# A change to a kernel

A Trainium2 kernel in Tile. Each change is traced through the code before it is run; then its result is given, and at the end why.

## The inputs

From the reference program:

~~~python
D_MODEL = 1024
BATCH = 1
SEQ = 1024
DEPTH = 1
DEC_BATCH = 1
DEC_SEQ = 1024
PAST_LEN = 128
HEAD_DIM = 64
N_HEADS = 8
N_KV = 2
GROUP = N_HEADS // N_KV
ATT_WIDTH = N_HEADS * HEAD_DIM
KV_WIDTH = N_KV * HEAD_DIM
GM_HEADS = 8
GM_HD = 64
GM_WIDTH = GM_HEADS * GM_HD
MIX_WIDTH = ATT_WIDTH + GM_WIDTH
IN_WIDTH = ATT_WIDTH + 2 * KV_WIDTH + 2 * GM_WIDTH
BLK = 128
WINDOW = 128
CHUNK = 128
N_BUCKETS = 32
MAX_DIST = 128
D_FF = int(math.ceil(8 * D_MODEL / 3 / 256) * 256)
EPS = 1e-6
NEG = -1e30
kernel_name = "hymba_style_window_gqa_gmlp_encoder"
_drawn_inputs = setup_inputs
def setup_inputs(seed: int = 0) -> dict:
    key = jax.random.key(seed)
    ks = jax.random.split(key, 20)
    f = jnp.float32
    nrm = lambda k, shape, s: jax.random.normal(k, shape, f) * s
    L = DEPTH
    return {
        "x_prompt": nrm(ks[0], (BATCH, SEQ, D_MODEL), 1.0),
        "x_sample": nrm(ks[1], (DEC_BATCH, DEC_SEQ, D_MODEL), 1.0),
        "rel_bias_table": nrm(ks[2], (N_BUCKETS, N_HEADS), 0.5),
        "norm1": 1.0 + nrm(ks[3], (L, D_MODEL), 0.05),
        "w_in": nrm(ks[4], (L, D_MODEL, IN_WIDTH), D_MODEL ** -0.5),
        "q_gain": 1.0 + nrm(ks[5], (L, HEAD_DIM), 0.05),
        "k_gain": 1.0 + nrm(ks[6], (L, HEAD_DIM), 0.05),
        "sink": nrm(ks[7], (L, N_HEADS), 0.5),
        "v_gain": 1.0 + nrm(ks[8], (L, GM_WIDTH), 0.05),
        "w_s": nrm(ks[9], (L, GM_HEADS, CHUNK, CHUNK), CHUNK ** -0.5),
        "b_s": 1.0 + nrm(ks[10], (L, GM_HEADS, CHUNK), 0.1),
        "attn_out_gain": 1.0 + nrm(ks[11], (L, ATT_WIDTH), 0.05),
        "gmlp_out_gain": 1.0 + nrm(ks[12], (L, GM_WIDTH), 0.05),
        "w_o": nrm(ks[13], (L, MIX_WIDTH, D_MODEL), MIX_WIDTH ** -0.5),
        "norm2": 1.0 + nrm(ks[14], (L, D_MODEL), 0.05),
        "w_gate": nrm(ks[15], (L, D_MODEL, D_FF), D_MODEL ** -0.5),
        "w_up": nrm(ks[16], (L, D_MODEL, D_FF), D_MODEL ** -0.5),
        "w_down": nrm(ks[17], (L, D_FF, D_MODEL), D_FF ** -0.5),
    }
def setup_inputs(seed=0):
    import zlib
    import numpy as np
    out = dict(_drawn_inputs(seed))
    spreads = {}
    factors = {'sink': 64.0, 'v_gain': 3.129, 'b_s': 3.565}
    for name, (base, spread) in spreads.items():
        noise = np.random.default_rng([zlib.crc32(name.encode()), seed]).standard_normal(out[name].shape)
        drawn = base * np.exp(spread * noise) if base else spread * noise
        out[name] = __import__('jax').numpy.asarray(drawn.astype(out[name].dtype))
    for name, factor in factors.items():
        out[name] = (out[name] * factor).astype(out[name].dtype)
    return out
~~~

## The kernel

This version passes the check below. Parts that the changes do not touch are left out, as marked.

~~~python
import math
from contextlib import ExitStack
import concourse.bass as bass
import concourse.tile as tile
from concourse import mybir
from concourse.masks import make_identity
from concourse._compat import with_exitstack
F32 = mybir.dt.float32
F32R = mybir.dt.float32r
F16 = mybir.dt.float16
AF = mybir.ActivationFunctionType
ALU = mybir.AluOpType
AX = mybir.AxisListType
P = 128
D = 1024
KD = D // P
NT = 16
TS = 8
NH = 8
NKV = 2
HD = 64
AW = 512
GW = 512
# ... lines 24 to 28 left out
GROUP = 4
# ... lines 30 to 44 left out
def plan_order(steps):
    seen = {}
    keys = []
    for n, (fn, _) in enumerate(steps):
        i = seen[fn.__name__] = seen.get(fn.__name__, -1) + 1
        keys.append((WHEN[fn.__name__][i] if WHEN else 0, n))
    return [n for _, n in sorted(keys)]
@with_exitstack
def kernel_body(
    ctx: ExitStack,
    tc: tile.TileContext,
    xn: bass.AP,
    xT: bass.AP,
    w_in: bass.AP,
    w_o: bass.AP,
    wg: bass.AP,
    wu: bass.AP,
    wd: bass.AP,
# ... lines 63 to 68 stand in the diff
):
    nc = tc.nc
    cp = ctx.enter_context(tc.tile_pool(name="cp", bufs=1))
    sm = ctx.enter_context(tc.tile_pool(name="sm", bufs=4))
    big = ctx.enter_context(tc.tile_pool(name="big", bufs=4))
    k4p = ctx.enter_context(tc.tile_pool(name="k4p", bufs=1))
# ... lines 75 to 81 stand in the diff
        return big.tile(list(shape), dt, tag="h16", name=name)
    def small(name, w, bufs=2, dt=F32):
        return sm.tile([P, w], dt, tag=f"s_{name}", name=name, bufs=bufs)
    def mm(name, shape):
        return psm.tile(list(shape), F32, tag="mm", name=name)
    def xx(name, shape):
        return psx.tile(list(shape), F32, tag="xx", name=name)
    def split_gain16(hi, lo, src, gain):
        nc.scalar.mul(hi, src, gain)
        nc.vector.scalar_tensor_tensor(lo, src, gain, hi, ALU.mult, ALU.subtract)
    load = nc.sync.dma_start
    store = nc.sync.dma_start
    ident = cp.tile([P, P], F32, name="ident")
    make_identity(nc, ident)
    nhalf = cp.tile([P, 16], F32, name="nhalf")
    nc.gpsimd.memset(nhalf, -0.5)
    pm = cp.tile([P, 2], F32, name="pm")
    nc.gpsimd.memset(pm[:, 0:1], -0.5)
    nc.gpsimd.memset(pm[:, 1:2], 0.5)
    onec = cp.tile([P, P], F32, name="onec")
    nc.gpsimd.memset(onec, 1.0)
    cst = cp.tile([P, 3 * KD + 2 * NH + 2], F32, name="cst")
    nc.sync.dma_start(cst, consts)
# ... lines 105 to 111 stand in the diff
    nc.vector.tensor_scalar(gsign, gprod, 0.0, -2.0, ALU.is_ge, ALU.mult)
    nc.vector.tensor_scalar_add(gsign, gsign, 1.0)
    nc.vector.tensor_mul(gprod, gprod, gsign)
    nc.vector.tensor_scalar_mul(gprod, gprod, -1.0 / math.sqrt(HD))
# ... lines 116 to 118 left out
    skc = cp.tile([P, NH], F32, name="skc")
    nc.vector.tensor_scalar(skc, sks, -1.0, SINK_CLAMP, ALU.mult, ALU.add)
    def rsqrt_mean(name, ms, w, eps, up=1.0):
        t = small(name + "_e", w)
        if up == 1.0:
            nc.vector.tensor_scalar_add(t, ms, eps)
        else:
            nc.vector.tensor_scalar(t, ms, eps, up**-2, ALU.add, ALU.mult)
        r = small(name + "_r", w)
        nc.gpsimd.tensor_tensor(r, t, nhalf[:, :w], ALU.pow)
        return r
    mix_a = [dr.tile([P, AW], F32, name=f"mix_a{t}") for t in range(NT)]
    xh_d = [dr.tile([P, 2, KD, P], F16, name=f"xh_d{t}") for t in range(NT)]
    gv_d = [dr.tile([P, GW], F32, name=f"gv_d{t}") for t in range(NT)]
# ... lines 133 to 139 stand in the diff
    rstd1 = [rstd_all[:, t : t + 1] for t in range(NT)]
    w_in_v = w_in.rearrange("(k p) c -> p k c", p=P)
    steps = []
    wq16 = h16("wq16", (P, 2, KD, 512), F16)
    misc = h16("misc", (P, 4096), F32)
    kv16 = misc[:, 0:2048].bitcast(F16).rearrange("p (z k c) -> p z k c", z=2, k=KD)
    ws16 = misc[:, 2048:3072].bitcast(F16).rearrange("p (z h c) -> p z h c", z=2, h=NH)
# ... lines 147 to 157 left out
    T = {}
# ... lines 159 to 161 left out
    def lazy(key, make):
        if key not in T:
            T[key] = make()
        return T[key]
    def tabs_rows():
        tabs = T["tabs"] = cp.tile([NKV * 16 + 1, NH], F32, name="tabs")
# ... lines 168 to 180 left out
    def warm_fill():
        T["warm"] = k4("S", "warm", (P, 512), F16)
        nc.vector.memset(T["warm"], 0.0)
    def warm_mm():
        ps = xx("ps_warm", [P, 512])
        for _ in range(8):
            nc.tensor.matmul(ps, T["warm"][:, 0:P], T["warm"], start=True, stop=True)
    def x0_load(k):
        xs = lazy(("xs0", k // 2), lambda: k4("XL", f"xs_s{k}", (P, 2, GROUP, P)))
        load(xs[:, k % 2], xT[0:GROUP, :, k, :].rearrange("t p j -> p t j"))
    def x0_hi(k):
        hi = lazy(("xh0", k // 2), lambda: k4("M", f"xh_s{k}", (P, 2, GROUP, P), F32R))
        nc.scalar.copy(hi[:, k % 2], T["xs0", k // 2][:, k % 2])
    def x0_lo(k):
        lo = lazy(("xl0", k // 2), lambda: k4("L", f"xl_s{k}", (P, 2, GROUP, P), F32R))
        hi = T["xh0", k // 2][:, k % 2]
        nc.vector.tensor_sub(lo[:, k % 2], T["xs0", k // 2][:, k % 2], hi.bitcast(F32))
    def wq_load(k):
        raw = lazy(("wqr", k // 2), lambda: k4("L", f"wqr{k}", (P, 2, AW)))
        load(raw[:, k % 2], w_in_v[:, k, 0:AW])
    def wq_raw(k):
        return T["wqr", k // 2][:, k % 2]
    def wq_hi(k):
        wt = T["wqt", k] = k4("S", f"wqt{k}", (P, 2, AW), F32R)
        nc.scalar.mul(wt[:, 0], wq_raw(k), g1s[:, k : k + 1])
# ... lines 206 to 301 left out
    def x16_mm(ps, x, w, ks):
        for k in ks:
            xh, xl = x[:, 0, k, :], x[:, 1, k, :]
# ... lines 305 to 349 left out
    def qkv_hi(k, kv):
        dst, src = (kv16, wkv_raw(k)) if kv else (wq16, wq_raw(k))
        nc.scalar.mul(dst[:, 0, k], src, g_of(S_QKV, k))
    def qkv_lo(k, kv):
        dst, src = (kv16, wkv_raw(k)) if kv else (wq16, wq_raw(k))
# ... lines 355 to 366 left out
    def g_load(z, n):
        src = w_in_v[:, 2 * n : 2 * n + 2, gc0[z] : gc0[z] + GW]
# ... lines 369 to 371 left out
        else:
            dst = g_block(z)[:, 2 * n + 2 : 2 * n + 4].rearrange("p k z c -> p k (z c)").bitcast(F32)
# ... lines 374 to 412 left out
    kT, vS, qT, live = {}, {}, {}, {}
# ... lines 414 to 422 left out
    def kv_mm(t, j):
# ... lines 424 to 429 left out
        for k in ks:
            xh, xl = x0(k, t)
# ... lines 432 to 437 left out
    def q_out(t):
        pq = pq0[t] if t < GROUP else T["pq", t]
        qk = qk_tile(t)
        dst = qk[:, 0:AW].rearrange("p (j v d) -> p v j d", v=NKV, d=HD)
        src = pq.rearrange("p (v j d) -> p v j d", v=NKV, d=HD)
# ... lines 443 to 469 left out
    def qk_sum(t):
        ss = T["ss", t] = small("qk_ss", 10)
# ... lines 472 to 483 left out
        nc.tensor.transpose(T["pk", t], T["qk", t][:, AW:640], ident)
# ... lines 485 to 487 left out
            nc.tensor.transpose(T["pt", t][:, j, :], T["qk", t][:, j * P : (j + 1) * P], ident)
# ... lines 489 to 497 left out
        nc.vector.scalar_tensor_tensor(k[:, 1, ks], T["pk", t], kg, k[:, 0, ks], ALU.mult, ALU.subtract)
# ... lines 499 to 506 left out
    def score_mm(t, hp):
        s = t // TS
        lo_b, nb, _ = band(t)
        W = nb * P
# ... lines 511 to 518 left out
    def score_out(t, hp, v):
        _, nb, off = band(t)
# ... lines 521 to 553 left out
    def p_hi(t, hp):
        W = band(t)[1] * P
        ph = T["ph", t, hp] = k4("M", f"ph{t}_{hp}", (P, 2, 2, W), F16)
        nc.scalar.copy(ph[:, 0], T["sc", t, hp][:, :, :W])
    def p_lo(t, hp):
        W = band(t)[1] * P
        ph = T["ph", t, hp]
        nc.vector.tensor_sub(ph[:, 1], T["sc", t, hp][:, :, :W], ph[:, 0])
    def p_turn(t, hp):
        W = band(t)[1] * P
        pT = T["pT", t, hp] = k4("L" if hp in (0, 3) else "M", f"pT{t}_{hp}", (P, 2, 2, W), F16)
        dst = pT.rearrange("p c j (b q) -> p (c j b) q", q=P)
        load(dst, T["ph", t, hp].rearrange("p c j w -> p (c j w)"), transpose=True)
    def pv_mm(t, hp, v):
        if ("po", t) not in T:
            T["po", t] = mm(f"po{t}", [P, NH, HD])
        lo_b, nb, _ = band(t)
# ... lines 571 to 689 left out
    def wo_gain_mm():
        T["psw"] = xx("ps_w", [P, KD])
        nc.tensor.matmul(T["psw"], onec, wss, start=True, stop=True)
    def wo_gain_add():
        tot = T["wtot"] = small("m", 1)
        nc.vector.tensor_reduce(tot, T["psw"], AX.X, ALU.add)
        nc.vector.tensor_scalar_add(tot, tot, 1e-37)
    def wo_gain_pow():
        r = T["wr"] = small("den", 1)
# ... lines 699 to 705 left out
    def wo_tiles(i):
        if i not in wo:
            wo[i] = [k4("M" if i < 4 else "L", f"wo{i}{c}", (P, 4, 512), F16) for c in "hl"]
        return wo[i]
    def wo_load(k, j):
        r = T["wraw", k, j] = k4("XN", f"wr{k + 4 * j}", (P, 2, 512))
        load(r, w_o[(k + 4 * j) * P : (k + 4 * j + 1) * P, :].rearrange("p (z d) -> p z d", z=2))
    def wo_mul(k, j):
        r = T["wraw", k, j]
        nc.scalar.mul(r, r, wgain[:, k + 4 * j : k + 4 * j + 1])
    def wo_block(k, i):
        return T["wraw", k, i // 2][:, i % 2]
    def wo_hi(k, i, b):
        nc.scalar.copy(wo_tiles(i)[0][:, k, :], wo_block(k, b))
# ... lines 720 to 722 left out
    def wo_sub(k, dst, a, b):
        nc.vector.tensor_sub(wo_block(k, dst), wo_block(k, a), wo_block(k, b))
    def wo6_load(z):
        st = T["wo6", z] = k4("XN", f"wq_{z}", (P, 2, 512))
        r0 = (4 + 2 * z) * P
        load(st, w_o[r0 : r0 + 2 * P, 512:D].rearrange("(k p) d -> p k d", p=P))
    def wo6_hi(k):
        nc.scalar.mul(wo_tiles(6)[0][:, k, :], T["wo6", k // 2][:, k % 2], wgain[:, 4 + k : 5 + k])
    def wo6_lo(k):
        w = wo_tiles(6)
        nc.vector.scalar_tensor_tensor(
            w[1][:, k, :], T["wo6", k // 2][:, k % 2], wgain[:, 4 + k : 5 + k], w[0][:, k, :], ALU.mult, ALU.subtract
        )
    EARLY = [(0, 0), (0, 1), (1, 0), (1, 1)]
    kss = cp.tile([P, 8], F32, name="kss")
    winvs, wsc = {}, {}
    n2r = cp.tile([P, 2], F32, name="n2_r")
    def norm_pair(name, total, mul, width=1):
        e = cp.tile([P, 2 * width], F32, name=name + "_e")
        r = cp.tile([P, 2 * width], F32, name=name + "_r")
        for j in range(2):
            nc.vector.tensor_scalar(e[:, j : j + 1], total, mul, 1e-37, ALU.mult, ALU.add)
        nc.gpsimd.tensor_tensor(r, e, pm, ALU.pow)
        return r
    def n2_sum():
        T["n2ss"] = small("m", 1)
        nc.scalar.activation(small("sums", KD), n2g, AF.Square, accum_out=T["n2ss"])
    def n2_mm():
        T["ps_n2"] = xx("ps_n2", [P, 1])
        nc.tensor.matmul(T["ps_n2"], onec, T["n2ss"], start=True, stop=True)
    def n2_add():
        e = T["n2e"] = small("den", 2)
        for j in range(2):
# ... lines 756 to 763 stand in the diff
        load(T["es", i], (wg, wu)[m][2 * p + i % 2].rearrange("p k c -> p (k c)"))
    def early_sum(i):
        nc.scalar.activation(T["es", i], T["es", i], AF.Square, accum_out=kss[:, i : i + 1])
    es_er = cp.tile([P, 2, 4], F32, name="es_er")
    for j, key in enumerate(EARLY):
        wsc[key], winvs[key] = es_er[:, 1, j : j + 1], es_er[:, 0, j : j + 1]
    def early_mm():
        T["ps_es"] = xx("ps_es", [P, 4, 2])
        nc.tensor.matmul(T["ps_es"], onec, kss, start=True, stop=True)
    def early_add():
        e = es_er[:, 0]
        nc.vector.tensor_reduce(e, T["ps_es"], AX.X, ALU.add)
        nc.vector.tensor_scalar(e, e, W_NORM**-2, 1e-37, ALU.mult, ALU.add)
    def early_pow():
        nc.gpsimd.tensor_tensor(es_er[:, 1], es_er[:, 0], nhalf[:, 0:4], ALU.pow)
    def early_out():
        e, r = es_er[:, 0], es_er[:, 1]
        nc.vector.tensor_mul(e, e, r)
        nc.vector.tensor_scalar_mul(e, e, n2r[:, 1:2])
    pairs = [(s * TS + q, s * TS + q + 4) for s in range(2) for q in range(4)]
    def mix_load(n, j, z):
        t = pairs[n][j]
        if ("mix", t) not in T:
            T["mix", t] = k4("XL", f"mix{t}")
        load(T["mix", t][:, z * 512 : (z + 1) * 512], (mix_a, mix_g)[z][t])
    def res_load(n, j):
        t = pairs[n][j]
        T["xr", t] = k4("XN", f"xr{t}")
        load(T["xr", t], xn[t])
    def mix_turn(n, j, z):
        t = pairs[n][j]
        pt = T["pm", n, 2 * j + z] = xx(f"pm{t}_{z}", [P, 4, P])
        for c in range(4):
            k = z * 4 + c
            nc.tensor.transpose(pt[:, c, :], T["mix", t][:, k * P : (k + 1) * P], ident)
    def o_sc(n):
        if ("osc", n) not in T:
            T["osc", n] = h16(f"sc{n}", (P, 8, 4, P), F32)
        return T["osc", n]
    def o_ops(n, i):
        if ("omo", n, i // 2) not in T:
            T["omo", n, i // 2] = k4("S", f"mo{n}_{i // 2}", (P, 2, 2, 4, P), F16)
        tl = T["omo", n, i // 2][:, i % 2]
        return tl[:, 0], tl[:, 1]
# ... lines 808 to 811 left out
    def mo_hi(n, i):
        nc.scalar.copy(o_ops(n, i)[0], o_src(n, i))
    def mo_lo(n, i):
        hi, lo = o_ops(n, i)
        nc.vector.tensor_sub(lo, o_src(n, i), hi)
    def mo_copy(n):
        nc.scalar.copy(o_sc(n)[:, 0], T["pm", n, 2])
    def mo_comb(n, c):
# ... lines 820 to 822 left out
        elif c == 2:
            nc.vector.tensor_sub(s2, s1, T["pm", n, 0])
        elif c == 3:
# ... lines 826 to 828 left out
    def o_product(n, i, part):
        bank = "abacdcd"[i]
        if i in (0, 1, 3, 4) and part == 0:
            T["w", n, bank] = mm(f"w{bank}{n}", [P, 512])
        ps, first, last = T["w", n, bank], i in (0, 1, 3, 4), True
        hi, lo = o_ops(n, i)
        for k in (2 * part, 2 * part + 1):
            wh, wl = wo[i][0][:, k, :], wo[i][1][:, k, :]
            more = dict(skip_group_check=not first)
            nc.tensor.matmul(ps, hi[:, k, :], wh, start=first and k == 0, stop=False, **more)
            nc.tensor.matmul(ps, hi[:, k, :], wl, start=False, stop=False, **more)
            nc.tensor.matmul(ps, lo[:, k, :], wh, start=False, stop=last and k == 3, **more)
    def o_flat(n, i):
        return o_sc(n)[:, i].rearrange("p a b -> p (a b)")
    def o_u2(n):
        nc.scalar.copy(o_flat(n, 5), T["w", n, "a"])
    def o_p7(n):
        nc.scalar.copy(o_flat(n, 6), T["w", n, "c"])
    def o_p5(n):
        nc.scalar.copy(o_flat(n, 7), T["w", n, "d"])
    def o_comb(n, c):
# ... lines 850 to 852 left out
        elif c == 1:
            nc.vector.tensor_add(p7, p7, u2)
        elif c == 2:
            nc.vector.tensor_add(o_flat(n, 0), T["w", n, "c"], u2)
        elif c == 3:
            nc.vector.tensor_add(p7, p7, p5)
        else:
            nc.vector.tensor_add(u2, T["w", n, "d"], u2)
    def o_done(n, j, z):
        x = T["xr", pairs[n][j]]
# ... lines 863 to 868 stand in the diff
        xs = T["x1", t] = k4("L", f"xs{t}")
        ms = T["ms1", t] = small("x_ms", 1)
        nc.scalar.activation(xs, T["xr", t], AF.Square, scale=1.0 / 32.0, accum_out=ms)
    def x1_eps(t):
# ... lines 873 to 959 stand in the diff
        p = visits[v][0]
        w = (wg, wu)[m]
        raws[key] = []
        for c in range(2):
            r = k4(tag or ("XL", "XN")[m], f"raw{v}_{m}_{c}", (P, KD, P))
            load(r, w[2 * p + c])
            raws[key].append(r)
    junk_e = []
    def square_sum(src, acc):
        if not junk_e:
            junk_e.append(k4("XN", "junk_e"))
        nc.scalar.activation(junk_e[0], src, AF.Square, accum_out=acc)
    def key_sum(key):
        ss = small("mx", 2)
        for c in range(2):
            square_sum(raws[key][c].rearrange("p k c -> p (k c)"), ss[:, c : c + 1])
        wsc[key] = ss
    def key_scale(key):
        p, m = key
        ss = wsc[key]
        ps = xx(f"pks{p}_{m}", [P, 2])
        nc.tensor.matmul(ps, onec, ss, start=True, stop=True)
        tot = small("m", 1)
        nc.vector.tensor_reduce(tot, ps, AX.X, ALU.add)
        e = small("den", 2)
        for j in range(2):
            nc.vector.tensor_scalar(e[:, j : j + 1], tot, W_NORM**-2, 1e-37, ALU.mult, ALU.add)
        r = small(("f", "sums")[m], 2)
        nc.gpsimd.tensor_tensor(r, e, pm, ALU.pow)
        iv = small(("rs", "v_ms")[m], 1)
        nc.vector.tensor_mul(iv, r[:, 1:2], n2r[:, 1:2])
        wsc[key], winvs[key] = r[:, 0:1], iv
    def raw_blocks(key):
        r0, r1 = raws[key]
        return r0[:, 0:4, :], r0[:, 4:8, :], r1[:, 0:4, :], r1[:, 4:8, :]
    def prep_comb(key, i, z):
        nm = "_".join(map(str, key))
        a11, a12, a21, a22 = raw_blocks(key)
        if (key, i // 2) not in ssum:
            ssum[key, i // 2] = k4("S", f"{('ss', 'st')[i // 2]}{nm}", (P, 2, 4, P))
        dst = ssum[key, i // 2]
        if i == 1 and z == 0:
            nc.vector.tensor_add(dst[:, 0], a21, a22)
        elif i == 1:
            nc.vector.tensor_sub(dst[:, 1], dst[:, 0], a11)
        elif z == 0:
            nc.vector.tensor_sub(dst[:, 0], a11, a21)
        else:
            nc.vector.tensor_sub(dst[:, 1], a12, ssum[key, 0][:, 1])
    def prep_src(key, i):
        a11, a12, _, a22 = raw_blocks(key)
# ... lines 1011 to 1013 left out
    def prep_hi(key, i):
        nm = "_".join(map(str, key))
        if (key, "t", i // 2) not in wops:
            wops[key, "t", i // 2] = k4("M", f"op{nm}_{i}", (P, 2, 2, 4, P), F16)
        op = wops[key, i] = wops[key, "t", i // 2][:, i % 2]
        nc.scalar.mul(op[:, 0], prep_src(key, i), wsc[key])
    def prep_lo(key, i):
        op = wops[key, i]
        nc.vector.scalar_tensor_tensor(op[:, 1], prep_src(key, i), wsc[key], op[:, 0], ALU.mult, ALU.subtract)
    def prep_op(key, i):
        if i in (1, 3):
            prep_comb(key, i, 0)
            prep_comb(key, i, 1)
        prep_hi(key, i)
        prep_lo(key, i)
    def product(key, s, i, ps, first, last):
        op = wops[key, i]
        th, tl = tops[s, i]
        for k in range(4):
            more = dict(skip_group_check=not first)
            nc.tensor.matmul(ps, op[:, 0, k, :], th[:, k, :], start=first and k == 0, stop=False, **more)
            nc.tensor.matmul(ps, op[:, 0, k, :], tl[:, k, :], start=False, stop=False, **more)
# ... lines 1036 to 1038 left out
    def last_step(i):
        for fn in last.get(i, ()):
            fn()
    asum = [cp.tile([P, 2 * NP], F32, name=f"asum{s}") for s in range(2)]
    wdss = cp.tile([P, NF], F32, name="wdss")
    def wd_sum(c):
# ... lines 1045 to 1072 stand in the diff
        key = (v, m)
        nm = f"{v}_{m}_{s}"
        bank = (mm, xx)[m]
        iv = winvs[key]
        if m == 0:
            gates[s, p] = [k4("S", f"g{s}_{p}_{c}", (P, 2, 512)) for c in range(2)]
        g0, g1 = gates[s, p]
        ua = k4("S", f"ua{nm}", (P, 2, 512))
        ub = k4("S", f"ub{nm}", (P, 2, 512))
        u2, p7, p5 = ua[:, 0], ub[:, 0], ub[:, 1]
        nxt = (v + 1, 0)
# ... lines 1084 to 1133 stand in the diff
            nc.vector.scalar_tensor_tensor(g, src, iv, g, ALU.mult, ALU.mult)
        out_ = gate if m == 0 else up
        pa = bank(f"pa{nm}", [P, 512])
        product(key, s, 0, pa, True, True)
        nc.scalar.copy(u2, pa)
# ... lines 1139 to 1148 left out
        nc.scalar.copy(p7, pc)
# ... lines 1150 to 1152 left out
        nc.scalar.copy(p5, pd)
# ... lines 1154 to 1166 left out
        if m == 1:
            del gates[s, p]
            for c, g in ((1, g1), (0, g0)):
                col = slice(2 * p + c, 2 * p + c + 1)
                square_sum(g.rearrange("p a b -> p (a b)"), asum[s][:, col])
            sa = k4("S", f"sa{s}_{p}", (P, 2, 512))
            sb = k4("S", f"sb{s}_{p}", (P, 2, 512))
# ... lines 1174 to 1178 left out
            for i, a in enumerate(acts):
                store(act_d[i][:, p, s, :], a)
    def add(fn, *args):
        steps.append((fn, args))
    def scale(j):
        for fn in (scale_mm, scale_add, scale_pow, scale_out):
            add(fn, j)
    def x_norm(t):
        for fn in (xn_load, xn_sum, xn_eps, xn_pow):
# ... lines 1188 to 1193 left out
        for fn in (x_hi, x_lo, x_turn, x_store):
# ... lines 1195 to 1199 left out
        for fn in (k_out, v_hi, v_lo, qk_sq, qk_sum, qk_pow, qk_scale, k_turn, q_turn, k_hi, k_lo, q_hi, q_lo):
            add(fn, t)
    def attention(t):
        for hp in range(4):
# ... lines 1204 to 1211 left out
        for fn in (sink_arg, sink_exp, inv_sum):
            add(fn, t)
        for hp in range(4):
            for v in range(NKV):
                add(pv_mm, t, hp, v)
        for fn in (o_out, o_sq, o_eps, o_pow, o_scale, o_store):
# ... lines 1218 to 1244 left out
        for fn in (x0_hi, x0_lo, wq_hi, wq_lo):
            add(fn, k)
        for part in range(3):
# ... lines 1248 to 1297 left out
    for fn in (ws_hi, ws_lo, vg_sum, vg_add, vg_pow, vg_out):
# ... lines 1299 to 1308 left out
    def wo_prep(k):
# ... lines 1310 to 1315 left out
        for dst, a, b in ((0, 1, 0), (1, 3, 1), (3, 3, 0), (2, 2, 3)):
            add(wo_sub, k, dst, a, b)
# ... lines 1318 to 1321 left out
        for fn in (gm_load, gm_y, gm_sq, gm_eps, gm_pow, gm_norm, gm_hi, gm_lo, gm_mm, gm_s):
# ... lines 1323 to 1327 left out
        for fn in (gu_out, gu_mul, gu_sq, gu_eps, gu_pow, gu_scale, gu_store):
# ... lines 1329 to 1336 left out
        if n in (6, 8, 10, 12):
            wo_prep((n - 6) // 2)
    for z in range(2):
        add(wo6_load, z)
# ... lines 1341 to 1347 stand in the diff
            for z in range(2):
                add(mix_load, n, j, z)
                add(mix_turn, n, j, z)
        for j in range(2):
            add(res_load, n, j)
        add(mo_copy, n)
        for i, c in ((0, None), (2, None), (5, 1), (3, 3), (4, None), (1, 2), (6, 4)):
            if c is not None:
                add(mo_comb, n, c)
# ... lines 1357 to 1382 stand in the diff
            for part in range(2):
                add(o_product, n, i, part)
            if i == 0:
                add(o_u2, n)
            elif i == 1:
                add(o_comb, n, 0)
            elif i == 2:
                add(o_done, n, 0, 0)
            elif i == 3:
                add(o_p7, n)
            elif i == 4:
                add(o_p5, n)
                add(o_comb, n, 1)
            elif i == 5:
# ... lines 1397 to 1401 left out
            else:
                add(o_comb, n, 4)
                add(o_done, n, 0, 1)
                x1_norm(t)
# ... lines 1406 to 1414 stand in the diff
    for fn in (early_mm, early_add, early_pow, early_out):
        add(fn)
    add(load_raw, (0, 0), "S")
    add(load_raw, (0, 1))
    for i in range(7):
        if i in (1, 3):
            add(prep_comb, (0, 0), i, 0)
            add(prep_comb, (0, 0), i, 1)
        add(prep_hi, (0, 0), i)
# ... lines 1424 to 1431 stand in the diff
    def all_sum(name, cols, mul):
        w = cols.shape[1]
        ps = xx(f"ps{name}", [P, w])
        nc.tensor.matmul(ps, onec, cols, start=True, stop=True)
        tot = cp.tile([P, 1], F32, name=name + "_t")
        nc.vector.tensor_reduce(tot, ps, AX.X, ALU.add)
        return norm_pair(name, tot, mul)
    wds = []
    blocks = [p for p, ss in visits if 1 in ss]
    def load_wd(p):
        if p < 4:
            if p % 2 == 0:
                wds.append(h16(f"wd{p}", (P, 2, 2, 2, 512), F32))
# ... lines 1445 to 1447 left out
        else:
            parts = [k4("L" if p < 10 else "M", f"wd{p}_{j}", (P, 2, 512)) for j in range(2)]
        for j in range(2):
            c = 2 * blocks[p] + j
            load(parts[j], wd[c * P : (c + 1) * P, :].rearrange("p (z d) -> p z d", z=2))
# ... lines 1453 to 1456 left out
    def act_scale(s):
        asc[s] = all_sum(f"asr{s}", asum[s], A_NORM**-2)
        dinv[s] = cp.tile([P, 1], F32, name=f"dinv{s}")
        nc.vector.tensor_mul(dinv[s], asc[s][:, 1:2], wdr[0][:, 1:2])
    def down_prep(i, p, late=None):
        st = k4("XL", f"as{i}_{p}", (P, 2, 512))
        load(st, act_d[i][:, blocks[p]])
        if i == 0:
            load_wd(p)
        x1, x2 = wblk[p][0][:, 0], wblk[p][0][:, 1]
        x3, x4 = wblk[p][1][:, 0], wblk[p][1][:, 1]
        a = k4("S", f"a{i}_{p}", (P, 2, 2, 512), F16)
        w = {0: x1, 2: x3, 3: x2, 5: x3, 4: x1, 6: x4}.get(i)
        if i == 1:
            wt = k4("M", f"wt{p}", (P, 512))
            w = wt
            nc.vector.tensor_sub(x1, x2, x1)
            nc.vector.tensor_sub(w, x4, x1)
            nc.vector.tensor_sub(x3, x3, w)
        elif i == 3:
            nc.vector.tensor_sub(w, x4, x2)
        wop = k4("M", f"wop{i}_{p}", (P, 2, 512), F16)
# ... lines 1479 to 1481 left out
        if late is None:
# ... lines 1483 to 1488 left out
    def down_mm(banks, group, first, last, more, which=(0, 1)):
        for b in range(8):
# ... lines 1491 to 1493 left out
            cs = slice(q * P, (q + 1) * P)
# ... lines 1495 to 1515 left out
    def y_load(i):
# ... lines 1517 to 1519 left out
        else:
            pairs = [k4("XN" if c < 3 else "S", f"y{i}_{c}", (P, 2, 512)) for c in range(4)]
# ... lines 1522 to 1533 left out
    for fn in late:
# ... lines 1535 to 1540 left out
    for n, (i, p) in enumerate(steps):
# ... lines 1542 to 1547 left out
        if p == 0 and not more:
            banks = [(mm, xx)[b // 4](f"pd{i}_{b}", [P, 512]) for b in range(8)]
        if n == len(steps) - 2:
            held = ops
        else:
            group = [held, ops] if n == len(steps) - 1 else [ops]
            down_mm(banks, group, p == 0 and not more, p == NP - 1, more)
        if i in corner and p == 2:
            ys = y_load(i)
        if i in (4, 5, 6) and p == 6:
            for b in range(8):
                src = (vb if i == 4 else ub)[:, b]
                nc.vector.scalar_tensor_tensor(ys[b], src, dinv[b // 4], ys[b], ALU.mult, ALU.add)
        if p < NP - 1:
            continue
        if i == 3:
            vb = h16("vb", (P, 8, 512), F32)
        for b in range(8):
            u, ps = ub[:, b], banks[b]
            if i == 0:
                nc.scalar.copy(u, ps)
            elif i == 1:
                nc.vector.tensor_add(u, ps, u)
            elif i == 3:
                nc.vector.tensor_add(vb[:, b], ps, u)
            else:
                t, sl = rows_of(b, i)
                nc.vector.scalar_tensor_tensor(ys[b], ps, dinv[b // 4], ys[b], ALU.mult, ALU.add)
                store(out[t][:, sl], ys[b])
_OUT_SHAPE = (NT, P, D)
# ... lines 1578 to 1593 left out
def _layout(inputs):
    import numpy as np
    a = {k: np.asarray(v) for k, v in inputs.items()}
    x = np.concatenate([a["x_prompt"], a["x_sample"]], axis=1).reshape(NT, P, D)
    xT = x.reshape(NT, P, KD, P).transpose(0, 3, 2, 1)
    def cols(w):
        return w[0].reshape(KD, P, NF, P).transpose(2, 1, 0, 3)
    def per_part(v):
        return v.reshape(-1, P).T
    both = [np.concatenate([a[k]] * 2, axis=1).reshape(P, 1) for k in ("q_gain", "k_gain")]
    sink = np.broadcast_to(a["sink"].reshape(1, NH), (P, NH))
    gains = np.concatenate([a["attn_out_gain"], a["gmlp_out_gain"]], axis=1)
    consts = [per_part(a["norm1"]), per_part(gains), per_part(a["norm2"]), sink, a["b_s"][0].T, *both]
    consts = np.concatenate(consts, axis=1)
    arrays = [
# ... lines 1609 to 1612 left out
        ("wg", cols(a["w_gate"])),
        ("wu", cols(a["w_up"])),
        ("wd", a["w_down"][0]),
# ... lines 1616 to 1621 stand in the diff
    return [(n, np.ascontiguousarray(v)) for n, v in arrays]
def kernel(**inputs):
    import concourse.bacc as _bacc
# ... lines 1625 to 1631 stand in the diff
        args.append(
            nc.dram_tensor(f"in_{name}_dram", a.shape, _mybir.dt.from_np(a.dtype), kind="ExternalInput").ap()
        )
# ... lines 1635 to 1638 left out
    y = r.results[0]["out_0_dram"].reshape(2, 1, TS * P, D)
    return y[0], y[1]
~~~

## The check

Each version is built for the chip and then run in the instruction-level simulator with its race detector on. The run must end, and the outputs must be finite and agree with the reference within bounds. A version can fail by a data race, a semaphore race, a deadlock, NaN or inf, wrong values, a read of memory that it has not written, or a refusal by the build. The simulator fills memory that was never written with NaN and refuses most reads of bytes that still belong to an earlier tile. Tile gives a tile its slot at its first write; tiles of one tag take their slots in the order in which the code first writes them, while other ready work may be reordered; a deadlock over slots is found when the kernel is built.

## Change 1, to the kernel above

~~~diff
--- before.py
+++ after.py
@@ -63,6 +63,7 @@
     wsT: bass.AP,
     consts: bass.AP,
     vg: bass.AP,
+    n2: bass.AP,
     tab: bass.AP,
     onehot: bass.AP,
     out: bass.AP,
@@ -75,7 +76,7 @@
     psm = ctx.enter_context(tc.tile_pool(name="psm", bufs=4, space=bass.MemoryType.PSUM))
     psx = ctx.enter_context(tc.tile_pool(name="psx", bufs=4, space=bass.MemoryType.PSUM))
     dr = ctx.enter_context(tc.tile_pool(name="dr", bufs=1, space=bass.MemoryType.DRAM))
-    slots = {"L": 12, "M": 8, "XL": 3, "XN": 3, "S": 9}
+    slots = {"L": 12, "M": 8, "XL": 5, "XN": 3, "S": 11}
     def k4(tag, name, shape=(P, D), dt=F32):
         return k4p.tile(list(shape), dt, tag=tag, name=name, bufs=slots[tag])
     def h16(name, shape=(P, KD, 512), dt=F32R):
@@ -105,7 +106,6 @@
     g1s, gos, n2g = (cst[:, n * KD : (n + 1) * KD] for n in range(3))
     sks, bss = (cst[:, 3 * KD + n * NH : 3 * KD + (n + 1) * NH] for n in range(2))
     qgs, kgs = (cst[:, 3 * KD + 2 * NH + n : 3 * KD + 2 * NH + n + 1] for n in range(2))
-    n2s = cp.tile([P, KD], F32, name="n2s")
     gains = cp.tile([P, 4], F32, name="gains")
     qg, kg, gprod, gsign = (gains[:, n : n + 1] for n in range(4))
     nc.vector.tensor_mul(gprod, qgs, kgs)
@@ -133,7 +133,7 @@
     gu_d = {t: dr.tile([P, GW], F32, name=f"gu_d{t}") for t in AHEAD}
     mix_g = [dr.tile([P, GW], F32, name=f"mix_g{t}") for t in range(NT)]
     x1_d = [dr.tile([P, D], F32, name=f"x1_d{t}") for t in range(NT)]
-    t_d = [[dr.tile([P, 4, 512], F32, name=f"t_d{s}_{i}") for i in range(7)] for s in range(2)]
+    nat_d = [[dr.tile([512, 2 - j // 3, 2, 512], F16, name=f"nat_d{s}_{j}") for j in range(4)] for s in range(1)]
     act_d = [dr.tile([P, NF // 2, 2, 512], F32, name=f"act_d{i}") for i in range(7)]
     row_d = dr.tile([NH, 512], F32, name="row_d")
     rstd_all = cp.tile([P, NT], F32, name="rstd_all")
@@ -756,8 +756,11 @@
             nc.vector.tensor_scalar(e[:, j : j + 1], T["ps_n2"], H_NORM**-2, 1e-37, ALU.mult, ALU.add)
     def n2_pow():
         nc.gpsimd.tensor_tensor(n2r, T["n2e"], pm, ALU.pow)
+    def n2_load():
+        T["n2row"] = k4("XL", "n2row")
+        nc.sync.dma_start(T["n2row"], n2.to_broadcast([P, D]))
     def n2_out():
-        nc.vector.tensor_scalar_mul(n2s, n2g, n2r[:, 0:1])
+        nc.vector.tensor_scalar_mul(T["n2row"], T["n2row"], n2r[:, 0:1])
     def early_load(i):
         p, m = EARLY[i // 2]
         T["es", i] = k4("XL", f"es{i}")
@@ -863,6 +866,7 @@
         src = {(0, 0): T["w", n, "a"], (1, 0): o_flat(n, 0), (1, 1): o_flat(n, 6), (0, 1): o_flat(n, 5)}[j, z]
         sl = slice(z * 512, (z + 1) * 512)
         nc.vector.scalar_tensor_tensor(x[:, sl], src, winv, x[:, sl], ALU.mult, ALU.add)
+    r1s = cp.tile([P, TS], F32, name="r1s")
     def x1_store(t):
         store(x1_d[t], T["xr", t])
     def x1_sq(t):
@@ -873,87 +877,104 @@
         e = T["e1", t] = small("x_e", 1)
         nc.vector.tensor_scalar_add(e, T["ms1", t], EPS)
     def x1_pow(t):
-        r = T["r1", t] = small("a_r", 1)
+        r = T["r1", t] = r1s[:, t - TS : t - TS + 1] if t >= TS else small("a_r", 1)
         nc.gpsimd.tensor_tensor(r, T["e1", t], nhalf[:, :1], ALU.pow)
     def x1_scale(t):
-        nc.scalar.mul(T["x1", t], T["xr", t], T["r1", t])
-    B11, T2, B21, T3, T1, T4, B22 = range(7)
-    def h2_turn(t, z):
-        pt = T["ph2", t, z] = xx(f"ph{t}_{z}", [P, 4, P])
-        for j in range(4):
-            k = z * 4 + j
-            nc.tensor.transpose(pt[:, j, :], T["x1", t][:, k * P : (k + 1) * P], ident)
-    def h2_out(t, z):
-        if ("hf", t) not in T:
-            T["hf", t] = k4("L", f"hf{t}", (P, KD, P))
-        for j in range(4):
-            k = z * 4 + j
-            nc.scalar.mul(T["hf", t][:, k, :], T["ph2", t, z][:, j, :], n2s[:, k : k + 1])
+        nc.vector.scalar_tensor_tensor(T["x1", t], T["xr", t], T["r1", t], T["n2row"], ALU.mult, ALU.mult)
     def h2_cs(t):
         s, i = divmod(t, TS)
         q = i % 4
         return s, slice(q * P, (q + 1) * P)
-    def h2_store(t, z):
+    def h2_block(t, i):
+        if i in (0, 2):
+            return T["x1", t][:, 256 * i : 256 * i + 512]
+        if i == 6:
+            return T["x1", t + 4][:, 512:D]
+        return T["hc", t, int(i == 3 or i == 5)][:, int(i in (1, 5))]
+    def h2_comb(t, c):
+        b11, b21 = (T["x1", t][:, 512 * z : 512 * z + 512] for z in range(2))
+        b12, b22 = (T["x1", t + 4][:, 512 * z : 512 * z + 512] for z in range(2))
+        dst = lazy(("hc", t, c // 2), lambda: k4("L", f"hc{t}_{c // 2}", (P, 2, 512)))[:, c % 2]
+        if c == 0:
+            nc.vector.tensor_sub(dst, b12, b11)
+        elif c == 1:
+            nc.vector.tensor_sub(dst, b22, T["hc", t, 0][:, 0])
+        elif c == 2:
+            nc.vector.tensor_sub(dst, b22, b12)
+        else:
+            nc.vector.tensor_sub(dst, b21, T["hc", t, 0][:, 1])
+    def h2_pack(t, j):
+        return lazy(("hp", t, j), lambda: k4("S", f"hp{t}_{j}", (P, 2, 2, 512), F16))
+    def h2_hi(t, i):
+        nc.scalar.copy(h2_pack(t, i // 2)[:, i % 2, 0], h2_block(t, i))
+    def h2_lo(t, i):
+        pk = h2_pack(t, i // 2)[:, i % 2]
+        nc.vector.tensor_sub(pk[:, 1], h2_block(t, i), pk[:, 0])
+    def h2_store(t, j):
         s, cs = h2_cs(t)
-        if t % TS < 4:
-            op = (B11, B21)[z]
-        else:
-            op = B22
-        store(t_d[s][op][:, :, cs], T["hf", t][:, 4 * z : 4 * z + 4, :])
-    def h2_comb(t, c):
-        def b(j, z):
-            return T["hf", t - 4 + 4 * j][:, 4 * z : 4 * z + 4, :]
-        dst = lazy(("ta", t, c // 2), lambda: k4("L", f"t{'ab'[c // 2]}{t}", (P, 2, 4, P)))[:, c % 2]
-        if c == 0:
-            nc.vector.tensor_sub(dst, b(1, 0), b(0, 0))
-        elif c == 1:
-            nc.vector.tensor_sub(dst, b(1, 1), T["ta", t, 0][:, 0])
-        elif c == 2:
-            nc.vector.tensor_sub(dst, b(1, 1), b(1, 0))
-        else:
-            nc.vector.tensor_sub(dst, b(0, 1), T["ta", t, 0][:, 1])
-    def h2_cstore(t, c):
-        s, cs = h2_cs(t)
-        store(t_d[s][(T1, T2, T3, T4)[c]][:, :, cs], T["ta", t, c // 2][:, c % 2])
-    tops = {}
-    top16 = {}
-    traw = {}
-    def top_load(s, i, z, tag="XL"):
-        traw[s, i, z] = k4(tag, f"tr{s}_{i}_{z}", (P, 2, 512))
-        load(traw[s, i, z], t_d[s][i][:, 2 * z : 2 * z + 2, :])
+        n = 1 if j == 3 else 2
+        store(nat_d[s][j][cs, 0:n], h2_pack(t, j)[:, 0:n])
+    tops, top16 = {}, {}
     def top_pair(s, i):
         if (s, i) not in tops:
             if i < 4:
-                if (s, i // 2) not in top16:
-                    top16[s, i // 2] = h16(f"top{s}_{i}", (P, 2, 2, 4, 512), F16)
-                tl = top16[s, i // 2][:, i % 2]
+                tl = lazy(("top16", s, i // 2), lambda: h16(f"top{s}_{i}", (P, 2, 2, 4, 512), F16))[:, i % 2]
                 tops[s, i] = (tl[:, 0], tl[:, 1])
             else:
                 tops[s, i] = tuple(k4("L", f"top{s}_{i}{c}", (P, 4, 512), F16) for c in "hl")
         return tops[s, i]
-    def top_hi(s, i, z):
-        nc.scalar.copy(top_pair(s, i)[0][:, 2 * z : 2 * z + 2, :], traw[s, i, z])
-    def top_lo(s, i, z):
-        hi, lo = top_pair(s, i)
-        zs = slice(2 * z, 2 * z + 2)
-        nc.vector.tensor_sub(lo[:, zs, :], traw[s, i, z], hi[:, zs, :])
-    def top_src(t, i):
-        if i in (0, 2):
-            return T["hf", t][:, 2 * i : 2 * i + 4, :]
-        return T["ta", t + 4, int(i == 3)][:, int(i == 1)]
-    def part_hi(t, i):
+    def h2_turn(t, j):
         s, cs = h2_cs(t)
-        nc.scalar.copy(top_pair(s, i)[0][:, :, cs], top_src(t, i))
-    def part_lo(t, i):
+        top_pair(s, 2 * j)
+        top_pair(s, 2 * j + 1)
+        dst = T["top16", s, j].rearrange("p i z k c -> p (i z k) c")[:, :, cs]
+        load(dst, h2_pack(t, j).rearrange("p i z d -> p (i z d)"), transpose=True)
+    def top_turn(s, i, z):
+        load(top_pair(s, i)[z], nat_d[s][i // 2][:, i % 2, z], transpose=True)
+    LATE = (0, 2, 6, 4, 3, 1, 5)
+    def late_load(t):
+        for u in (t, t + 4):
+            T["x1", u] = k4("XL", f"xl{u}")
+            load(T["x1", u], x1_d[u])
+    def late_block(t, i):
+        u, z = {0: (t, 0), 4: (t, 0), 2: (t, 1), 5: (t, 1), 3: (t + 4, 0), 6: (t + 4, 1), 1: (t + 4, 1)}[i]
+        return T["x1", u][:, 512 * z : 512 * z + 512]
+    def late_split(t, i):
+        n = LATE.index(i)
+        pk = lazy(("lp", t, n // 2), lambda: k4("S", f"lp{t}_{n // 2}", (P, 2, 2, 512), F16))[:, n % 2]
+        src = late_block(t, i)
+        nc.scalar.copy(pk[:, 0], src)
+        nc.vector.tensor_sub(pk[:, 1], src, pk[:, 0])
         s, cs = h2_cs(t)
-        hi, lo = top_pair(s, i)
-        nc.vector.tensor_sub(lo[:, :, cs], top_src(t, i), hi[:, :, cs])
-    def top_conv(s, i, z):
-        top_hi(s, i, z)
-        top_lo(s, i, z)
+        pair = top_pair(s, i)
+        if i < 4:
+            dst = T["top16", s, i // 2][:, i % 2].rearrange("p z k c -> p (z k) c")[:, :, cs]
+            load(dst, pk.rearrange("p z d -> p (z d)"), transpose=True)
+        else:
+            for z in range(2):
+                load(pair[z][:, :, cs], pk[:, z], transpose=True)
+    def late_comb(t, i):
+        a, b = {4: (3, 0), 3: (6, 3), 1: (6, 4), 5: (2, 1)}[i]
+        nc.vector.tensor_sub(late_block(t, i), late_block(t, a), late_block(t, b))
+    def late_steps():
+        for t in range(TS, TS + 4):
+            yield lambda: late_load(t)
+            for u in (t, t + 4):
+                yield lambda: x1_scale(u)
+            for i in (0, 2, 6):
+                yield lambda: late_split(t, i)
+            def both():
+                late_comb(t, 4)
+                late_comb(t, 3)
+            yield both
+            for i in (4, 3):
+                yield lambda: late_split(t, i)
+            for i in (1, 5):
+                yield lambda: late_comb(t, i)
+                yield lambda: late_split(t, i)
     raws, wops, ssum = {}, {}, {}
     NP = NF // 2
-    visits = [(0, (0,))] + [(p, (0, 1)) for p in range(1, NP)] + [(0, (1,))]
+    visits = [(p, (0,)) for p in range(3)] + [(p, (0, 1)) for p in range(3, NP)] + [(p, (1,)) for p in range(3)]
     mats = [(v, m, s) for v, (p, ss) in enumerate(visits) for s in ss for m in range(2)]
     def load_raw(key, tag=None):
         v, m = key
@@ -1045,28 +1066,12 @@
         st = k4("XL", f"wds{c}")
         load(st, wd[c * P : (c + 1) * P, :])
         nc.scalar.activation(st, st, AF.Square, accum_out=wdss[:, c : c + 1])
-    tq = [(i, z) for i in range(7) for z in range(2)]
-    tn = [0]
-    def top_step():
-        k = tn[0]
-        tn[0] += 1
-        if k % 2 == 0:
-            if k >= 4:
-                top_conv(1, *tq[k // 2 - 2])
-            top_load(1, *tq[k // 2])
-        elif k == 2 * len(tq) - 1:
-            top_conv(1, *tq[-2])
-            top_conv(1, *tq[-1])
+    second = late_steps()
     wd_next = iter(range(NF))
     def wd_step():
         c = next(wd_next, None)
         if c is not None:
             wd_sum(c)
-    def soon(key, i):
-        if i == 0:
-            load_raw(key, "XN")
-        for j in {2: (0, 1), 3: (2, 3), 4: (4,), 5: (5,), 6: (6,)}.get(i, ()):
-            prep_op(key, j)
     def matrix(n):
         v, m, s = mats[n]
         p, ss = visits[v]
@@ -1084,50 +1089,41 @@
         live = v + 1 < len(visits)
         def prep(i):
             first, final = s == ss[0], s == ss[-1]
-            if v == 0:
-                if m == 0:
-                    prep_op((0, 1), i)
-                else:
-                    soon((1, 0), i)
-                top_step()
-                return
-            if v == 1 and first:
-                if m == 0:
-                    soon((1, 1), i)
-                top_step()
-                if m == 0:
-                    return
-            elif m == 0 and first:
-                prep_op((v, 1), i)
-                if live and i == 0:
-                    load_raw(nxt)
+            for step in second:
+                step()
+                break
             if n == len(mats) - 1:
                 last_step(i)
+            if m == 0 and first:
+                prep_op((v, 1), i)
             if not live:
                 return
+            if m == 1 and final:
+                prep_op(nxt, i)
+            if len(ss) == 1:
+                key = (v + 1, m)
+                if i == 0:
+                    load_raw(key)
+                if i == 3 and key not in EARLY:
+                    key_sum(key)
+                if i == 5 and key not in EARLY:
+                    key_scale(key)
+                return
+            if m == 0 and first and i == 0:
+                load_raw(nxt)
             if m == 1 and first:
-                if v == 1:
-                    if i == 3:
-                        load_raw(nxt)
-                elif i == 1:
+                if i == 1:
                     key_sum(nxt)
-                if v > 1 and i in ((3, 5, 6) if v < 6 else (3, 5)):
+                if i in ((3, 5, 6) if v < 9 else (3, 5)):
                     wd_step()
             if m == 0 and final:
                 if i == 0:
-                    if v == 1:
-                        key_sum(nxt)
-                    else:
-                        key_scale(nxt)
+                    key_scale(nxt)
                     load_raw((v + 1, 1))
-                if i == 2 and v == 1:
-                    key_scale(nxt)
                 if i == 4:
                     key_sum((v + 1, 1))
-            if m == 1 and final:
-                prep_op(nxt, i)
-                if i == 5:
-                    key_scale((v + 1, 1))
+            if m == 1 and final and i == 5:
+                key_scale((v + 1, 1))
         def gate(dst, src):
             nc.scalar.activation(dst, src, AF.Silu, scale=iv)
         def up(g, src):
@@ -1341,7 +1337,7 @@
         for k in (2 * z, 2 * z + 1):
             add(wo6_hi, k)
             add(wo6_lo, k)
-    for fn in (n2_sum, n2_mm, n2_add, n2_pow, n2_out):
+    for fn in (n2_load, n2_sum, n2_mm, n2_add, n2_pow, n2_out):
         add(fn)
     def mix_prep(n):
         for j in range(2):
@@ -1357,26 +1353,18 @@
             add(mo_hi, n, i)
             add(mo_lo, n, i)
     def x1_norm(t):
-        for fn in (x1_store, x1_sq, x1_eps, x1_pow, x1_scale):
+        for fn in (x1_store, x1_sq, x1_eps, x1_pow):
             add(fn, t)
-    def part(t, i):
-        add(part_hi, t, i)
-        add(part_lo, t, i)
+        if t < TS:
+            add(x1_scale, t)
     def h2(t):
-        for z in range(2):
-            add(h2_turn, t, z)
-            add(h2_out, t, z)
-            if t < 4:
-                part(t, 2 * z)
-            elif t % TS < 4 or z == 1:
-                add(h2_store, t, z)
-        if t % TS >= 4:
-            for c in range(4):
+        for c, i in ((None, 0), (None, 2), (0, 4), (1, 1), (2, 3), (3, 5), (None, 6)):
+            if c is not None:
                 add(h2_comb, t, c)
-                if t < TS and c in (1, 2):
-                    part(t - 4, 2 * c - 1)
-                else:
-                    add(h2_cstore, t, c)
+            add(h2_hi, t, i)
+            add(h2_lo, t, i)
+        for j in range(4):
+            add(h2_turn if t < 4 and j < 2 else h2_store, t, j)
     def pair(n):
         t, u = pairs[n]
         for i in range(7):
@@ -1406,9 +1394,8 @@
     for n in range(len(pairs)):
         mix_prep(n)
         pair(n)
-        for t in pairs[n]:
-            h2(t)
         if n < 4:
+            h2(pairs[n][0])
             for i in (2 * n, 2 * n + 1):
                 add(early_load, i)
                 add(early_sum, i)
@@ -1424,8 +1411,7 @@
         add(prep_lo, (0, 0), i)
     for i in (4, 5, 6):
         for z in range(2):
-            for fn in (top_load, top_hi, top_lo):
-                add(fn, 0, i, z)
+            add(top_turn, 0, i, z)
     for n in plan_order(steps):
         fn, args = steps[n]
         fn(*args)
@@ -1616,6 +1602,7 @@
         ("wsT", a["w_s"][0].transpose(2, 0, 1)),
         ("consts", consts),
         ("vg", a["v_gain"].reshape(1, GW)),
+        ("n2", a["norm2"].reshape(1, D)),
         ("tab", a["rel_bias_table"]),
         ("onehot", _bucket_onehot()),
     ]
@@ -1625,7 +1612,7 @@
     import concourse.tile as _tile
     from concourse import mybir as _mybir
     from concourse.bass_utils import run_bass_kernel_spmd as _run
-    nc = _bacc.Bacc("TRN2", target_bir_lowering=False, num_devices=1)
+    nc = _bacc.Bacc("TRN2", target_bir_lowering=False, num_devices=1, dynamic_dma_scratch_size=256)
     arrays, args = {}, []
     for name, a in _layout(inputs):
         arrays[f"in_{name}_dram"] = a
~~~

### Trace

1. The hunks in order.
 - A new input `n2` is added.
 - k4 slots: XL goes 3 to 5, S goes 9 to 11.
 - `n2s` (32 B) goes.
 - `t_d` becomes the F16 DRAM tiles `nat_d[0][0..3]`.
 - `n2_load` puts `n2row` in an XL slot, and `n2_out` scales it.
 - `r1s` [P, 8] holds r1 for tiles 8..15.
 - `x1_scale` becomes one vector instruction.
 - `h2_*` work on natural rows and turn by DMA (tags L, S, h16). `late_*` do the second sequence (XL, S, h16, L).
 - `visits` becomes three single-sequence visits, nine double, three single.
 - `prep` draws one step from `second` per call.
 - `x1_norm` scales only `t < TS`. `h2` runs only for `n < 4`. `top_turn` replaces the loads.
 - `dynamic_dma_scratch_size=256` is passed.

2. Space. The printed slots grow by 2 XL and 2 S, 4 KiB each, so 16 KiB per partition; the scratch argument is evidently meant to give that back. The total cannot be formed because pool lines are left out.

3. Algebra of the first sequence. `h2_comb`: c=0 gives b12−b11, c=1 gives b22 minus that, c=2 gives b22−b12, c=3 gives b21 minus the c=1 result. These are the removed T1, T2, T3, T4. `h2_block` maps i=4 to hc0[0], 1 to hc0[1], 3 to hc1[0], 5 to hc1[1], agreeing with the old numbering. Blocks 0, 2 and 6 read b11, b21 and b22.

4. Shapes. `h2_turn`: the source is [128, 2048] F16, the destination [128, 16, 128] with rows of 512. `top_turn`: the source is [512, 512], the destination [128, 4, 512]. `nat_d[0][2]` has 2 operands and `nat_d[0][3]` has one; `n = 1 if j == 3 else 2` matches. Partition counts are multiples of 16, the dtype is 2 bytes and the issuer is sync, as the Trainium skill's DMA page asks of a transpose. All transposes printed go through `load = nc.sync.dma_start`, so there is one transposing stream.

5. Does the in-place `late_comb` lose an operand? Block 4 overwrites b11 after split 0; block 3 overwrites b12 after block 4 has read it; block 1 overwrites b22 after split 6 and after block 3; block 5 overwrites b21 after split 2. Each is the right difference.

6. Do the lambdas see the wrong `t`? `step()` runs before the generator resumes, so `t`, `u` and `i` are current. `break` leaves the generator open, because `second` holds it. Per `t` there are 1+2+3+1+2+4 = 13 steps, so 52 in all. With seven prep calls per matrix, three single visits give 42 and visit 3's first sequence 14 more: 56 before sequence 1 is multiplied. That suffices; the call sites of `prep` are left out.

7. Who writes what the late `x1_scale` reads? `late_load(8)` sets `T["x1", 8] = k4("XL", "xl8")` and loads `x1_d[8]` into it. The next step calls `x1_scale(8)`: `scalar_tensor_tensor(T["x1", t], T["xr", t], T["r1", t], T["n2row"], ...)`. The input is `T["xr", 8]`, not the tile just loaded. No printed line rebinds it after `res_load`: `T["xr", t] = k4("XN", f"xr{t}")`. The reloaded bytes are simply overwritten, and the XN tile gains a reader inside matrix 0.

8. The values would still be right, since xr8 holds the same rows as `x1_d[8]`. The question is the slots. XN has `"XN": 3`. The code writes xr8, xr12, xr9, xr13, xr10, xr14, xr11, xr15 in that order; a tile's release depends on all its accessors. Before this change all uses of xr8 ended inside `x1_norm(8)`. Now all eight live until their late scale, with three slots.

9. Can reordering rescue it? xr8, xr12 and xr9 fill XN; xr13 needs a release. Suppose `late_load(8)` is hoisted: xl8 and xl12 need XL slots after mix11 and mix15. `n2row` holds one of five. The turns of pair 7 use four xx banks, freed by pair 6's `mo_*`; this can go ahead. So scale(8) and scale(12) may run early and release two slots. That leaves xr9, xr13, xr10 resident, with xr14 waiting.

10. The next release needs scale(9), scale(13) or scale(10). Scale(9) needs xl9. XL order after xl12: `load_raw((1, 0))` in `prep(0)` of matrix 0 takes two slots (`("XL", "XN")[m]` with m=0). The five are then n2row, xl8, xl12 and raw1_0 twice, so xl9 waits for one of them.

11. Can xl8 or xl12 release? Their splits write top16(1, 0), an h16 tile that comes after `sc7` in tag order. The big pool has `bufs=4`: top16(0,0) and top16(0,1) stay until the sequence 0 products, leaving two slots for `sc5`, `sc6`, `sc7`. top16(1,0) needs `sc6` or an earlier holder gone, and `sc6` lasts until `o_done(6, 1, ...)` reads `o_flat`, which writes xr14. xr14 is what waits.

12. Can raw1_0 release? It needs `prep_op((1, 0), i)`, which writes M tiles. M has 8 slots, filled by `wo_tiles(0..3)`, two each, until pair 7's products end; then ops (0,0) and (0,1), four each, go ahead of (1,0). Op (1,0) therefore needs product (0,0), whose `pa` is an mm bank after pair 7's. `o_done(7, 0, 0)` reads `T["w", 7, "a"]` while writing xr11, which follows xr14 in XN. The same wait again.

13. n2row cannot release either: it is read by scale(15). So every XL holder waits for XN and XN waits for XL. `WHEN` is left out, but it only permutes the steps before the matrices; all eight xr tiles still precede the late scales.

14. Weighing. Algebra, step count and transposes close. The one fault is the stale `T["xr", u]` in the late `x1_scale`, which stretches eight tiles over three slots. No order of ready work breaks the cycle, so the forecast is that a slot deadlock will be found when the kernel is built. An untested space total is the lesser risk.

Verdict before the run: it deadlocks (chance of passing: 5 in 100).

### Result

The version deadlocked.

~~~text
DeadlockException: Deadlock detected!
Tile xr14_7457 (needed by I-7458, InstDMACopy from kernel.py::795) is waiting for a slot of tag 'XN' of pool 'k4p' (bufs=3); all of that tag's slots are held by xr10_7455, xr13_7289, xr9_7287.
Tile xl9_8119 (needed by I-8120, InstDMACopy from kernel.py::938) is waiting for a slot of tag 'XL' of pool 'k4p' (bufs=5); all of that tag's slots are held by n2row_6255, raw1_0_0_7841, raw1_0_1_7843, xl12_7836, xl8_7834.
If the tiles on a line above must be live at the same time, raise bufs= for their tag or give some of them another tag.
  line 1623, in kernel: with _tile.TileContext(nc) as tc:
~~~

## Trying a fix

Steps 7 to 13 found it: `x1_scale` still reads `T["xr", u]`, so xr9, xr13 and xr10 fill XN's three slots while xr14 waits; XL's five, with xl9 waiting, close the cycle. `late_load` must bind both names to the reloaded tile.

~~~diff
--- before.py
+++ after.py
@@ -935,5 +935,5 @@
     def late_load(t):
         for u in (t, t + 4):
-            T["x1", u] = k4("XL", f"xl{u}")
+            T["x1", u] = T["xr", u] = k4("XL", f"xl{u}")
             load(T["x1", u], x1_d[u])
     def late_block(t, i):
~~~

The late scale now works in place on the XL tile, so each xr tile of the second sequence ends inside `x1_norm` and XN drains. XL then peaks at `n2row`, two xl tiles and two raw tiles, exactly five; L has twelve for the operands 4 to 6 of both sequences. The tight counts, the space total and left-out lines are the remaining risk, as is a value fault that the deadlock hid. Chance of passing: 85 in 100.

The patched version passed the check.

The pass confirms that binding both names to the reloaded tile ends the deadlock, and that space and values hold in the check; the exact XL peak was not measured and the patched version was not run on a chip. The patch cures the fault for the check and gives up no part of the change: the late scale now uses the reload. A separate late scale in `late_steps`, reading `T["x1", u]`, would mend the same slip, so the "must" of the try is too strong.

## Why change 1 failed

A tile's slot comes back only after all its accessors, so one late reader holds a slot for the whole span. Before the change `x1_scale` ran inside `x1_norm`, beside the other uses, and each residual tile was done there. The reload is a sound stand-in, because `x1_store` put the same rows into `x1_d`.

On a chip. The build stops while the instructions are being ordered, so no program exists and nothing reaches a chip.

The trace in hindsight. The forecast was right. Steps 7 and 8 decided it, and steps 9 and 10 named the holders of both tags exactly; the message confirms both lists.

One count is false. Step 1 says that `visits` has "nine double" entries. `D_FF` is 2816, and `cols` cuts it into `NF` blocks of 128, so `NF` is 22 and `NP` is 11; `range(3, NP)` then gives eight. The forecast does not rest on that count.

Steps 11 and 12 rest partly on left-out lines, for the remaining `o_done` calls and the big pool's other tiles, and the message does not name those links. Step 11 also gives a wrong reason: a split's copy and subtraction read the xl tile into an S tile, and only the transposing load, which reads that S tile, writes top16(1, 0), so the h16 wait does not by itself hold xl8 or xl12. Step 12 shows only one of the four mm banks held, which does not by itself stop `pa`. A shorter link is that `load_raw((0, 1))` takes XN tiles after the residual tiles in the steps as written. The first S tile of `prep_comb` and the M tiles of `prep_hi` for (0, 1) are made from them, and come ahead of the S tiles of the late splits and of the M tiles for (1, 0). That link assumes that `WHEN` keeps this order and that `prep` is called with rising `i`, which left-out lines decide. The space doubt of step 2 is settled by the patched version, which has the same slots and scratch argument and passed.

To carry over. When a consumer moves past a reload, check that it reads the reloaded tile; if it still names the old tile, count how many of those now live at once against the tag's slots and follow each holder's release.
